# A change to a kernel

A Trainium2 kernel in Tile. Each change is traced through the code before it is run; then its result is given, and at the end why.

## The inputs

From the reference program:

~~~python
D_MODEL = 1024
BATCH = 1
SEQ = 128
DEPTH = 1
DEC_BATCH = 1
DEC_SEQ = 512
PAST_LEN = 128
GRID_W = 64
N_MIXERS = 2
BRANCH_WIDTH = D_MODEL
N_FOURIER_GROUPS = 4
HEAD_DIM = 64
N_HEADS = BRANCH_WIDTH // HEAD_DIM
N_KV_HEADS = 4
GQA_GROUP = N_HEADS // N_KV_HEADS
KV_WIDTH = N_KV_HEADS * HEAD_DIM
WINDOW = 128
BLOCK = 128
ROPE_THETA = 10000.0
EPS = 1e-6
NEG_INF = -1e30
kernel_name = "hybrid_fnet_swa_dit_step"
_drawn_inputs = setup_inputs
def setup_inputs(seed: int = 0) -> dict:
    key = jax.random.key(seed)
    ks = jax.random.split(key, 24)
    f32 = jnp.float32
    D, E = D_MODEL, BRANCH_WIDTH
    nrm = lambda k, shape, s: jax.random.normal(k, shape, f32) * s
    return {
        "x_prompt": nrm(ks[0], (BATCH, SEQ, D), 1.0),
        "x_sample": nrm(ks[1], (DEC_BATCH, DEC_SEQ, D), 1.0),
        "cache_k_l1": nrm(ks[2], (DEC_BATCH, PAST_LEN, N_KV_HEADS, HEAD_DIM), 1.0),
        "cache_v_l1": nrm(ks[3], (DEC_BATCH, PAST_LEN, N_KV_HEADS, HEAD_DIM), 1.0),
        "c": nrm(ks[4], (DEC_BATCH, D), 1.0),
        "c_ctx": nrm(ks[5], (D,), 1.0),
        "norm_w_l0": 1.0 + nrm(ks[6], (D,), 0.02),
        "w_mod_l0": nrm(ks[7], (D, 3 * D), 0.5 * D ** -0.5),
        "b_mod_l0": nrm(ks[8], (3 * D,), 0.02),
        "w_in_l0": nrm(ks[9], (D, 2 * E), D ** -0.5),
        "w_out_l0": nrm(ks[10], (E, D), E ** -0.5),
        "norm_w_l1": 1.0 + nrm(ks[11], (D,), 0.02),
        "w_mod_l1": nrm(ks[12], (D, 3 * D), 0.5 * D ** -0.5),
        "b_mod_l1": nrm(ks[13], (3 * D,), 0.02),
        "w_in_l1": nrm(ks[14], (D, 2 * E + 2 * KV_WIDTH), D ** -0.5),
        "q_norm_w_l1": 1.0 + nrm(ks[15], (HEAD_DIM,), 0.02),
        "k_norm_w_l1": 1.0 + nrm(ks[16], (HEAD_DIM,), 0.02),
        "sink_l1": nrm(ks[17], (N_HEADS,), 0.5),
        "w_out_l1": nrm(ks[18], (E, D), E ** -0.5),
    }
def setup_inputs(seed=0):
    import zlib
    import numpy as np
    out = dict(_drawn_inputs(seed))
    spreads = {}
    factors = {'norm_w_l0': 8.0, 'b_mod_l0': 4.866}
    for name, (base, spread) in spreads.items():
        noise = np.random.default_rng([zlib.crc32(name.encode()), seed]).standard_normal(out[name].shape)
        drawn = base * np.exp(spread * noise) if base else spread * noise
        out[name] = __import__('jax').numpy.asarray(drawn.astype(out[name].dtype))
    for name, factor in factors.items():
        out[name] = (out[name] * factor).astype(out[name].dtype)
    return out
~~~

## The kernel

This version passes the check below.

~~~python
from contextlib import ExitStack
import numpy as np
import concourse.bass as bass
import concourse.tile as tile
from concourse import mybir
from concourse._compat import with_exitstack
F32 = mybir.dt.float32
F32R = mybir.dt.float32r
F16 = mybir.dt.float16
AF = mybir.ActivationFunctionType
ALU = mybir.AluOpType
PSUM = bass.MemoryType.PSUM
P = 128
D = 1024
SL = 512
SC = 128
T = SL + SC
X_SHIFT, X_CTX, X_LAT, X_SIN = 0, 2, 67, 324
X_END = 642
X_COLS = 644
KT = D // P
G = 4
EPS = 1e-6
X_BITS = 8
T_BITS = 23
DESCALE = 2.0 ** -(X_BITS + T_BITS)
BINS = np.concatenate([4 * np.arange(64), 4 * np.arange(64) + 2, 2 * np.arange(128) + 1])
ORDER_L = np.concatenate([BINS, [256], 512 - BINS[1:]])
ORDER_C = np.concatenate([np.arange(64), [64], 128 - np.arange(1, 64)])
ORDER_K = np.concatenate([np.arange(128), [128], 256 - np.arange(1, 128)])
ORDER_E = np.concatenate([256 * g + ORDER_K for g in range(G)])
C_EE, C_EO, C_O0, C_O1, C_CT = 0, 128, 256, 512, 768
C_SEQ = 898
C_COS, C_SIN, C_ALT, C_ODD = 0, 128, 256, 384
C_CH = 896
C_SEL, C_KV, C_MISC = 0, 2, 4
def seq_tables():
    def cs(bins, rows, n):
        ang = 2 * np.pi * ((rows[:, None] * bins[None, :]) % n) / n
        return np.cos(ang), np.sin(ang)
    s = np.arange(128)
    out = np.zeros((P, C_SEQ))
    c, q = cs(4 * np.arange(64), s, 512)
    q[:, 0] = np.where(s % 2 == 0, 1.0, -1.0)
    out[:, C_EE : C_EE + 128] = np.concatenate([c, q], 1)
    c, q = cs(4 * np.arange(64) + 2, s, 512)
    out[:, C_EO : C_EO + 128] = np.concatenate([c, q], 1)
    for base, at in ((0, C_O0), (128, C_O1)):
        c, q = cs(2 * np.arange(128) + 1, s + base, 512)
        out[:, at : at + 256] = np.concatenate([c, q], 1)
    out *= 2.0**T_BITS / np.sqrt(512 * 256.0)
    c, q = cs(np.arange(64), ORDER_C, 128)
    q[:, 0] = np.where(ORDER_C % 2 == 0, 1.0, -1.0)
    out[:, C_CT : C_CT + 128] = np.concatenate([c, q], 1) * (2.0**T_BITS / np.sqrt(128 * 256.0))
    return out
def channel_tables():
    out = np.zeros((P, C_CH))
    k = np.arange(128)
    ang = 2 * np.pi * ((k[:, None] * k[None, :]) % 256) / 256
    out[:, C_COS : C_COS + 128] = np.cos(ang)
    out[:, C_SIN : C_SIN + 128] = -np.sin(ang)
    out[:, C_ALT] = np.where(k % 2 == 0, 1.0, -1.0)
    for g in range(G):
        for row in (g, 4 + g, 32 + g, 36 + g):
            out[row, C_ODD + 128 * g : C_ODD + 128 * g + 128] = np.where(k % 2 == 0, 0.0, -2.0)
    return out.astype(np.float32)
def misc_tables():
    out = np.zeros((P, C_MISC))
    for j in range(4):
        out[32 * j, C_SEL] = 1.0
        out[32 * j + 1, C_SEL + 1] = 1.0
    out[:, C_KV] = 128 / np.sqrt(128 * 256.0)
    out[:, C_KV + 1] = 512 / np.sqrt(512 * 256.0)
    return out.astype(np.float32)
@with_exitstack
def fourier_step(ctx: ExitStack, tc: tile.TileContext, a):
    nc = tc.nc
    ctx.enter_context(tc.manual_schedule(engines={mybir.EngineType.PE, mybir.EngineType.SP}))
    const = ctx.enter_context(tc.tile_pool(name="const", bufs=1))
    xpool = ctx.enter_context(tc.tile_pool(name="xpool", bufs=KT))
    wpool = ctx.enter_context(tc.tile_pool(name="wpool", bufs=7))
    mpool = ctx.enter_context(tc.tile_pool(name="mpool", bufs=4))
    tmp = ctx.enter_context(tc.tile_pool(name="tmp", bufs=2))
    acc_ps = ctx.enter_context(tc.tile_pool(name="acc_ps", bufs=1, space=PSUM))
    side_ps = ctx.enter_context(tc.tile_pool(name="side_ps", bufs=3, space=PSUM))
    p1_cm = tc.tile_pool(name="p1", bufs=1)
    p1 = p1_cm.__enter__()
    def bank(name):
        return side_ps.tile([P, 512], F32, tag="side", name=name)
    small = const.tile([P, 6 * KT + C_MISC + 4 * KT], F32, name="small")
    misc = small[:, 6 * KT : 6 * KT + C_MISC]
    w_mid = small[:, 6 * KT + C_MISC :].rearrange("p (k g) -> p k g", g=G)
    ident = const.tile([P, P], F32, name="ident")
    sel = misc[:, C_SEL : C_SEL + 2]
    H = D // 2
    xn = [p1.tile([P, D], F32, name=f"xn{i}") for i in range(5)]
    for i in (0, 2, 1):
        nc.sync.dma_start(xn[i], a["x_nat"][i])
    for h in range(2):
        nc.sync.dma_start(xn[3][:, H * h : H * h + H], a["x_nat"][3][:, H * h : H * h + H])
    nc.sync.dma_start(small, a["small"])
    wm = {}
    def load_mod(k):
        for q in range(2):
            wm[k, q] = mpool.tile([P, 4, 256], F32, name=f"wm{k}_{q}", tag="wm")
            nc.sync.dma_start(wm[k, q], a["w_mod"][k, :, 4 * q : 4 * q + 4, :])
    load_mod(0)
    nc.sync.dma_start(xn[4], a["x_nat"][4])
    seq_h = const.tile([P, C_SEQ], F16, name="seq_h")
    seq_l = const.tile([P, C_SEQ], F16, name="seq_l")
    for t, src in ((seq_h, a["seq_h"]), (seq_l, a["seq_l"])):
        nc.sync.dma_start(t, src)
    raw, wsplit = {}, {}
    def load_piece(n):
        if n < 48:
            c, k = divmod(n, KT)
            src = a["w_in"][c, k] if c < 4 else a["w_out"][c - 4, k]
            raw[n] = wpool.tile([P, 512], F32, name=f"ws{n}", tag="ws", bufs=5)
            nc.sync.dma_start(raw[n], src)
    def fold_piece(n):
        if n < 16:
            t = raw[n]
            raw[n] = wpool.tile([P, 512], F32, name=f"wf{n}", tag="wf", bufs=2)
            nc.vector.tensor_tensor(raw[n][:, 0:256], t[:, 0:256], t[:, 256:512], op=ALU.add)
            nc.vector.tensor_tensor(raw[n][:, 256:512], t[:, 0:256], t[:, 256:512], op=ALU.subtract)
    def high_piece(n):
        if n < 48:
            hi = wpool.tile([P, 512], F32R, name=f"wh{n}", tag="wh")
            nc.scalar.copy(hi, raw[n])
            wsplit[n] = (hi, None)
    def low_piece(n):
        if n < 48:
            t, hi = raw.pop(n), wsplit[n][0]
            lo = wpool.tile([P, 512], F32R, name=f"wl{n}", tag="wl")
            nc.vector.tensor_tensor(lo, t, hi, op=ALU.subtract)
            wsplit[n] = (hi, lo)
    def split_piece(n):
        fold_piece(n)
        high_piece(n)
        low_piece(n)
    load_piece(0)
    nc.sync.dma_start(ident, a["ident"])
    load_mod(1)
    load_piece(1)
    mhalf = const.tile([P, 2], F32, name="mhalf")
    warm = const.tile([P, 1], F32, name="warm")
    cs = const.tile([P, KT, 32], F32, name="cs")
    b_zero = const.tile([P, 2, X_SIN], F32, name="b_zero")
    mid = const.tile([40, X_SIN], F32R, name="mid")
    w_mid_s = const.tile([P, KT, 2 * G], F32R, name="w_mid_s")
    nc.gpsimd.memset(mhalf, -0.5)
    nc.scalar.activation(warm, mhalf[:, 0:1], AF.Silu)
    nc.gpsimd.memset(cs, 0.0)
    nc.gpsimd.memset(b_zero, 0.0)
    nc.gpsimd.tensor_copy(mid, b_zero[0:40, 0, :])
    nw = small[:, 2 * KT : 3 * KT]
    b_shift = small[:, 3 * KT : 4 * KT]
    b_scale = const.tile([P, KT], F32, name="b_scale")
    nw2 = const.tile([P, KT], F32, name="nw2")
    kv = misc[:, C_KV : C_KV + 2]
    def condition():
        for j in range(2):
            nc.scalar.activation(cs[:, :, j], small[:, j * KT : (j + 1) * KT], AF.Silu)
        nc.gpsimd.tensor_scalar(b_scale, small[:, 4 * KT : 5 * KT], 1.0, None, ALU.add)
        nc.gpsimd.tensor_scalar(nw2, nw, DESCALE, None, ALU.mult)
        nc.gpsimd.tensor_copy(w_mid_s[:, :, 0:G], w_mid)
        nc.gpsimd.tensor_tensor(w_mid_s[:, :, G : 2 * G], w_mid, w_mid_s[:, :, 0:G], op=ALU.subtract)
    ss = const.tile([P, 6], F32, name="ss")
    r256 = const.tile([P, 5], F32, name="r256")
    c1, c0 = 2.0 ** (-2 * X_BITS) / D, EPS * 2.0 ** (-2 * X_BITS)
    junk = p1.tile([P, D], mybir.dt.bfloat16, name="junk")
    def square(i, c0, c1, at):
        nc.scalar.activation(
            junk[:, c0:c1], xn[i][:, c0:c1], AF.Square, accum_out=ss[:, at : at + 1]
        )
    def square_dve(i, at):
        t = p1.tile([P, D], F32, name="squares")
        nc.vector.scalar_tensor_tensor(
            t, xn[i], 1.0, xn[i], ALU.mult, ALU.mult, accum_out=ss[:, at : at + 1]
        )
    v = const.tile([P, 5], F32, name="v")
    def mean(i, at, plus=c0):
        nc.gpsimd.tensor_scalar(v[:, i : i + 1], ss[:, at : at + 1], c1, plus, ALU.mult, ALU.add)
    def rms(i, j):
        cols = slice(i, j, 2)
        nc.gpsimd.tensor_tensor(r256[:, cols], v[:, cols], mhalf[:, 0 : (j - i + 1) // 2], op=ALU.pow)
    fold = {
        n: [p1.tile([P, D], F16, name=f"{n}_{q}") for q in "hl"] for n in ("aa", "ab", "b0", "b1", "c")
    }
    part = {n: p1.tile([P, H], F32, name=n) for n in ("y0", "y1", "b0", "b1", "s0", "s1", "aa", "ab")}
    def at_half(c0, c1):
        return slice(c0 % H, c0 % H + c1 - c0)
    def fold_scale(i, c0, c1, dve=False):
        y, x, r = part[f"y{i}"][:, at_half(c0, c1)], xn[i + 2][:, c0:c1], r256[:, i + 2 : i + 3]
        if dve:
            nc.vector.tensor_scalar(y, x, r, None, ALU.mult)
        else:
            nc.scalar.activation(y, x, AF.Identity, scale=r)
    def fold_pair(i, c0, c1):
        y, b, s = (part[n][:, at_half(c0, c1)] for n in (f"y{i}", f"b{i}", f"s{i}"))
        x, r = xn[i][:, c0:c1], r256[:, i : i + 1]
        nc.vector.scalar_tensor_tensor(s, x, r, y, ALU.mult, ALU.add)
        nc.vector.scalar_tensor_tensor(b, x, r, y, ALU.mult, ALU.subtract)
    def fold_sum(c0, c1):
        to = at_half(c0, c1)
        s0, s1, aa, ab = (part[n][:, to] for n in ("s0", "s1", "aa", "ab"))
        nc.vector.tensor_tensor(aa, s0, s1, op=ALU.add)
        nc.vector.tensor_tensor(ab, s0, s1, op=ALU.subtract)
    NAMES = ("b0", "b1", "aa", "ab")
    def fold_high(c0, c1, names=NAMES):
        for n in names:
            nc.scalar.copy(fold[n][0][:, c0:c1], part[n][:, at_half(c0, c1)])
    def fold_low(c0, c1, names=NAMES):
        for n in names:
            hi, lo = (x[:, c0:c1] for x in fold[n])
            nc.vector.tensor_tensor(lo, part[n][:, at_half(c0, c1)], hi, op=ALU.subtract)
    def fold_ctx(c0, c1):
        hi, lo = (x[:, c0:c1] for x in fold["c"])
        r = r256[:, 4:5]
        nc.scalar.activation(hi, xn[4][:, c0:c1], AF.Identity, scale=r)
        nc.vector.scalar_tensor_tensor(lo, xn[4][:, c0:c1], r, hi, ALU.mult, ALU.subtract)
    sh = const.tile([P, KT, 2], F32, name="sh")
    a2 = const.tile([P, KT, 2], F32, name="a2")
    a8 = const.tile([P, KT, 2], F32, name="a8")
    sh2 = const.tile([P, KT, 2], F32, name="sh2")
    mods = {}
    idle = const.tile([P, 512], F16, name="idle")
    def warm_up(out, n):
        for _ in range(n):
            nc.tensor.matmul(out, idle[:, 0:P], idle, start=True, stop=True)
    def modulate(k):
        pm = bank(f"pm{k}")
        if k == 0:
            warm_up(pm, 9)
        for ko in range(KT):
            j = ko % 4
            if k == 0 and ko == 4:
                warm_up(bank("warm"), 4)
            nc.tensor.matmul(
                pm[32 * j : 32 * j + 32, 0:256], cs[:, ko, :], wm[k, ko // 4][:, j, :],
                start=ko < 4, stop=ko >= 4,
            )
        t = tmp.tile([P, 256], F32, name="part")
        nc.scalar.copy(t, pm[:, 0:256])
        mods[k] = (pm, t)
    def scale_shift(k):
        pm, t = mods.pop(k)
        m = pm[:, 256:260]
        for j in range(2):
            nc.tensor.matmul(
                m[:, 2 * j : 2 * j + 2], t[:, 128 * j : 128 * j + 128], sel, start=True, stop=True
            )
        nc.vector.tensor_scalar(
            a2[:, k, :], m[:, 0:2], b_scale[:, k : k + 1], nw2[:, k : k + 1], ALU.add, ALU.mult
        )
        nc.vector.tensor_scalar(sh[:, k, :], m[:, 2:4], b_shift[:, k : k + 1], None, ALU.add)
        xh = xpool.tile([P, X_COLS], F32R, name=f"xh{k}", tag="ah")
        xl = xpool.tile([P, X_COLS], F32R, name=f"xl{k}", tag="al")
        xs[k] = (xh, xl)
        nc.gpsimd.tensor_tensor(sh2[:, k, :], sh[:, k, :], kv, op=ALU.mult)
        nc.gpsimd.tensor_copy(xh[:, 0:2], sh2[:, k, :])
        nc.gpsimd.tensor_tensor(xl[:, 0:2], sh2[:, k, :], xh[:, 0:2], op=ALU.subtract)
    xs, seqs = {}, {}
    ctx_ps = {}
    def seq_products(k, out, terms):
        kk = slice(P * k, P * k + P)
        jobs = []
        for name, at, width in terms:
            hi, lo = fold[name]
            jobs += [(hi, seq_h, at, width), (lo, seq_h, at, width)]
        jobs += [(fold[name][0], seq_l, at, width) for name, at, width in terms]
        for n, (x_, t_, at, width) in enumerate(jobs):
            nc.tensor.matmul(
                out, x_[:, kk], t_[:, at : at + width], start=n == 0, stop=n == len(jobs) - 1
            )
    def sequence(k):
        pl = bank(f"pl{k}")
        view = pl.rearrange("p (q n) -> p q n", q=2)
        seq_products(k, view[:, :, 128:256], [("b0", C_O0, 256), ("b1", C_O1, 256)])
        seq_products(k, view[:, :, 0:64], [("aa", C_EE, 128)])
        seq_products(k, view[:, :, 64:128], [("ab", C_EO, 128)])
        pc = bank(f"pc{k}")
        seq_products(k, pc[:, 0:130], [("c", C_CT, 130)])
        seqs[k] = (pl, pc)
    def pair(x):
        first = x[:, X_CTX : X_CTX + 65]
        return bass.AP(
            first.tensor, first.offset, [first.ap[0], [X_COLS - X_CTX - 65, 2], first.ap[1]]
        )
    def evacuate(k):
        pl, pc = seqs.pop(k)
        cv = pc[:, 0:130].rearrange("p (q n) -> p q n", q=2)
        sl, sc = a2[:, k, 1:2], a2[:, k, 0:1]
        lat = [x[:, X_LAT : X_LAT + SL] for x in xs[k]]
        ctx = [pair(x) for x in xs[k]]
        nc.scalar.activation(lat[0], pl, AF.Identity, scale=sl)
        nc.scalar.activation(ctx[0], cv, AF.Identity, scale=sc)
        nc.vector.scalar_tensor_tensor(lat[1], pl, sl, lat[0], ALU.mult, ALU.subtract)
        nc.vector.scalar_tensor_tensor(ctx[1], cv, sc, ctx[0], ALU.mult, ALU.subtract)
    accs = {}
    def chunk(c):
        if c not in accs:
            accs[c] = [acc_ps.tile([P, 512], F32, name=f"acc{c}_{f}", tag=f"acc{f}") for f in range(5)]
            if c == 5:
                accs[c].append(bank("acc5_5"))
        return accs[c]
    def three(n, act):
        (wh, wl), (xh, xl) = wsplit[n], act
        return ((wh, xh), (wl, xh), (wh, xl))
    def product_u(n, f):
        c, k = divmod(n, KT)
        cols = slice(0, X_SIN) if f < 2 else slice(X_SIN, X_END)
        acc = chunk(c)[f][:, 0 : cols.stop - cols.start]
        for i, (w_, x_) in enumerate(three(n, xs[k])):
            nc.tensor.matmul(
                acc, w_[:, P * f : P * f + P], x_[:, cols],
                start=k == 0 and i == 0, stop=k == KT - 1 and i == 2,
            )
    def product_mid(k):
        acc = chunk(0)[4][0 : 2 * G, 0:X_SIN]
        for i, x_ in enumerate(xs[k]):
            nc.tensor.matmul(
                acc, w_mid_s[:, k, :], x_[:, 0:X_SIN],
                start=k == 0 and i == 0, stop=k == KT - 1 and i == 1,
            )
    def product(n, f, act, cols=slice(0, SL)):
        c, k = divmod(n, KT)
        acc = chunk(c)[f][:, cols] if cols.start == 0 else chunk(c)[5][:, cols]
        for i, (w_, x_) in enumerate(three(n, act)):
            nc.tensor.matmul(
                acc, w_[:, P * f : P * f + P], x_[:, cols],
                start=k == 0 and i == 0, stop=k == KT - 1 and i == 2,
            )
    def product_ctx(n, act):
        c, k = divmod(n, KT)
        acc = chunk(c)[4]
        for i, (w_, x_) in enumerate(three(n, act)):
            nc.tensor.matmul(
                acc, x_[:, SL:T], w_, start=k == 0 and i == 0, stop=k == KT - 1 and i == 2
            )
    ch_h = const.tile([P, C_CH], F32R, name="ch_h")
    ch_l = const.tile([P, 2 * P], F32R, name="ch_l")
    chs = {}
    def load_channel_tables():
        chs["raw"] = p1.tile([P, C_CH], F32, name="ch")
        nc.sync.dma_start(chs["raw"], a["ch"])
    def split_channel_tables():
        t = chs.pop("raw")
        nc.scalar.copy(ch_h, t)
        nc.vector.tensor_tensor(ch_l, t[:, 0 : 2 * P], ch_h[:, 0 : 2 * P], op=ALU.subtract)
    late = {}
    def open_late():
        p1_cm.__exit__(None, None, None)
        p2 = ctx.enter_context(tc.tile_pool(name="p2", bufs=KT))
        late["xt"] = late["u"] = p2
        late["yl"] = [p2.tile([P, SL], F32, name=f"yl{e}", tag="y") for e in range(KT)]
        late["yc"] = p2.tile([P, KT, SC], F32, name="yc", bufs=1)
    us = {}
    def shift_u(acc):
        dc = acc[:, X_CTX : X_LAT + 1 : X_LAT - X_CTX]
        t = tmp.tile([P, 2], F32, name="dc")[0 : acc.shape[0]]
        nc.vector.tensor_copy(t, acc[:, 0:2])
        nc.vector.tensor_tensor(dc, dc, t, op=ALU.add)
    def split_u(c, f):
        g = 2 * c + f % 2
        if f < 2:
            shift_u(accs[c][f])
            us[g] = [late["u"].tile([P, X_END], F32R, name=f"u{q}{g}", tag="u") for q in "hl"]
        cols = slice(X_CTX, X_SIN) if f < 2 else slice(X_SIN, X_END)
        src = accs[c][f][:, X_CTX:X_SIN] if f < 2 else accs[c][f][:, 0 : X_END - X_SIN]
        hi, lo = (x[:, cols] for x in us[g])
        nc.scalar.copy(hi, src)
        nc.vector.tensor_tensor(lo, src, hi, op=ALU.subtract)
    def split_mid():
        acc = accs[0][4][0 : 2 * G, :]
        shift_u(acc)
        src = acc[:, X_CTX:X_SIN]
        hi, lo = (mid[p : p + 2 * G, X_CTX:X_SIN] for p in (0, 32))
        nc.scalar.copy(hi, src)
        nc.vector.tensor_tensor(lo, src, hi, op=ALU.subtract)
    def transform(out, at, uh, ul, last=True):
        tb = slice(at, at + P)
        nc.tensor.matmul(out, ch_h[:, tb], uh, start=True, stop=False)
        nc.tensor.matmul(out, ch_h[:, tb], ul, start=False, stop=False)
        nc.tensor.matmul(out, ch_l[:, tb], uh, start=False, stop=last)
    def middle(out, g):
        tb = slice(C_ODD + P * g, C_ODD + P * g + P)
        nc.tensor.matmul(out, ch_h[0:40, tb], mid[:, X_CTX:X_SIN], start=False, stop=True)
    def alternate(out, uh, ul):
        tb = slice(C_ALT, C_ALT + P)
        nc.tensor.matmul(out, ch_h[:, tb], uh, start=True, stop=False)
        nc.tensor.matmul(out, ch_h[:, tb], ul, start=False, stop=True)
    def channel(g):
        pa, pb, pe = bank(f"pa{g}"), bank(f"pb{g}"), bank(f"pe{g}")
        uh, ul = us.pop(g)
        cos, sin = slice(X_CTX, X_SIN), slice(X_SIN, X_END)
        w = X_SIN - X_CTX
        transform(pb[:, 0 : X_END - X_SIN], C_SIN, uh[:, sin], ul[:, sin])
        transform(pa[:, 0:w], C_COS, uh[:, cos], ul[:, cos], False)
        middle(pa[:, 0:w], g)
        alternate(pe[:, 0:w], uh[:, cos], ul[:, cos])
        bs = b_zero[:, g % 2, :]
        nc.scalar.copy(bs[:, 66:321], pb[:, 0:255])
        nc.scalar.copy(bs[:, 1:64], pb[:, 255:318])
        y1, y2 = late["yl"][2 * g], late["yl"][2 * g + 1]
        c1, c2 = late["yc"][:, 2 * g, :], late["yc"][:, 2 * g + 1, :]
        nc.vector.tensor_tensor(y1[:, 0:257], pa[:, 65:w], bs[:, 65:w], op=ALU.add)
        nc.vector.tensor_tensor(y2[:, 0:257], pa[:, 65:w], bs[:, 65:w], op=ALU.subtract)
        nc.vector.tensor_tensor(c1[:, 0:65], pa[:, 0:65], bs[:, 0:65], op=ALU.add)
        nc.vector.tensor_tensor(c2[:, 0:65], pa[:, 0:65], bs[:, 0:65], op=ALU.subtract)
        nc.scalar.copy(y1[:, 257:512], y2[:, 1:256])
        nc.scalar.copy(y2[:, 257:512], y1[:, 1:256])
        nc.scalar.copy(y2[0:1, 0:257], pe[0:1, 65:w])
        nc.scalar.copy(y2[0:1, 257:512], pe[0:1, 66:321])
        nc.scalar.copy(c2[0:1, 0:65], pe[0:1, 0:65])
    def mirror_context():
        y1, y2 = late["yc"][:, 0::2, :], late["yc"][:, 1::2, :]
        nc.vector.tensor_copy(y2[:, :, 65:128], y1[:, :, 1:64])
        nc.vector.tensor_copy(y1[:, :, 65:128], y2[:, :, 1:64])
        nc.vector.tensor_copy(y1[0:1, :, 65:128], y1[0:1, :, 1:64])
        nc.vector.tensor_copy(y2[0:1, :, 65:128], y2[0:1, :, 1:64])
    turned = {}
    def turn_copy(c):
        turned[c] = tmp.tile([P, 512], F32, name=f"turn{c}", tag="turn")
        nc.scalar.copy(turned[c], accs[c][4])
    def turn(c):
        pt, t = bank(f"turned{c}"), turned.pop(c)
        for e in range(4):
            nc.tensor.transpose(pt[:, 128 * e : 128 * e + 128], t[:, 128 * e : 128 * e + 128], ident)
        return pt
    rb = const.tile([P, T], F32, name="rb")
    xt, hs = {}, {}
    def spread_rms(i):
        pr = bank(f"pr{i}")
        for j in range(4 * i, min(4 * i + 4, 5)):
            nc.tensor.matmul(
                pr[:, P * (j % 4) : P * (j % 4) + P],
                r256[:, j : j + 1].to_broadcast([P, P]), ident, start=True, stop=True,
            )
        if i == 1:
            nc.scalar.copy(rb[:, SL:T], pr[:, 0:P])
        chs["pr"] = pr
    def spread_rms_copy():
            rt = tmp.tile([P, T], F32, name="rt", tag="t", bufs=4)
            nc.scalar.copy(rt[:, 0:SL], chs.pop("pr"))
            for at, src in (
                (0, rt[:, 0:256:4]), (64, rt[:, 2:256:4]), (128, rt[:, 1:256:2]),
                (256, rt[:, 256:257]), (257, rt[:, 508:256:-4]), (320, rt[:, 510:256:-4]),
                (384, rt[:, 511:256:-2]),
            ):
                nc.gpsimd.tensor_copy(rb[:, at : at + src.shape[-1]], src)
    def load_tokens(k):
        xt[k] = late["xt"].tile([P, T], F32, name=f"xt{k}", tag="xt")
        nc.sync.dma_start(xt[k], a["x_t"][k])
    def plain(k):
        hh = xpool.tile([P, X_COLS], F32R, name=f"hh{k}", tag="ah")
        hl = xpool.tile([P, X_COLS], F32R, name=f"hl{k}", tag="al")
        t1 = tmp.tile([P, T], F32, name="t1", tag="t", bufs=4)
        for j, cols in ((1, slice(0, SL)), (0, slice(SL, T))):
            s, b = a8[:, k, j : j + 1], sh[:, k, j : j + 1]
            nc.vector.scalar_tensor_tensor(
                t1[:, cols], xt[k][:, cols], s, rb[:, cols], ALU.mult, ALU.mult
            )
            nc.scalar.activation(hh[:, cols], t1[:, cols], AF.Identity, bias=b)
            nc.vector.scalar_tensor_tensor(
                hl[:, cols], t1[:, cols], b, hh[:, cols], ALU.add, ALU.subtract
            )
        hs[k] = (hh, hl)
    ys, zs = {}, {}
    def silu_z(c):
        for f in range(4):
            zs[f] = tmp.tile([P, SL], F32, name=f"z{f}", tag="t", bufs=4)
            nc.scalar.activation(zs[f], accs[c][f], AF.Silu)
    def mix(c, f):
        y = late["yl"][4 * (c - 2) + f]
        nc.vector.tensor_tensor(y, y, zs[f], op=ALU.mult)
    def mix_ctx(c):
        pt = turn(c)
        zc = tmp.tile([P, 4, SC], F32, name="zc", tag="turn")
        nc.scalar.activation(zc.rearrange("p e n -> p (e n)"), pt, AF.Silu)
        y = late["yc"][:, 4 * (c - 2) : 4 * (c - 2) + 4, :]
        nc.vector.tensor_tensor(y, y, zc, op=ALU.mult)
    def split_y(e):
        yh = xpool.tile([P, X_COLS], F32R, name=f"yh{e}", tag="ah")
        yl = xpool.tile([P, X_COLS], F32R, name=f"yl{e}", tag="al")
        for src, cols in ((late["yl"][e], slice(0, SL)), (late["yc"][:, e, :], slice(SL, T))):
            nc.scalar.copy(yh[:, cols], src)
            nc.vector.tensor_tensor(yl[:, cols], src, yh[:, cols], op=ALU.subtract)
        ys[e] = (yh, yl)
    gate = const.tile([P, KT], F32, name="gate")
    ones = const.tile([P, P], F32, name="ones")
    ones_r = const.tile([P, P], F32R, name="ones_r")
    nc.gpsimd.memset(ones, 1.0)
    nc.gpsimd.tensor_copy(ones_r, ones)
    gacc, xc, wg = {}, {}, {}
    def load_gate(ko):
        wg[ko] = mpool.tile([P, D], F32, name=f"wg{ko}", tag="wm")
        nc.sync.dma_start(wg[ko], a["w_gate"][ko])
    def gate_products(ko):
        w = wg.pop(ko)
        if ko == 0:
            for n in range(2):
                for j in range(2):
                    gacc[j, n] = late["u"].tile([P, X_END], F32, name=f"gacc{j}{n}", tag="u")[:, 0:512]
                    nc.gpsimd.memset(gacc[j, n], 0.0)
                    nc.sync.dma_start(gacc[j, n][0:1, :], a["b_gate"][:, 512 * n : 512 * n + 512])
                xc[n] = late["u"].tile([P, X_END], F32, name=f"xc{n}", tag="u")[:, 0:512]
                nc.sync.dma_start(xc[n], a["x_nat"][4][:, 512 * n : 512 * n + 512])
        for n in range(2):
            for j in range(2):
                t = gacc[j, n]
                nc.vector.scalar_tensor_tensor(
                    t, w[:, 512 * n : 512 * n + 512], cs[:, ko, j : j + 1], t, ALU.mult, ALU.add
                )
    gb = {}
    def split_gates():
        for n in range(2):
            hi = tmp.tile([P, 512], F32R, name=f"gh{n}", tag="g")
            lo = tmp.tile([P, 512], F32R, name=f"gl{n}", tag="g")
            nc.scalar.copy(hi, gacc[0, n])
            nc.vector.tensor_tensor(lo, gacc[0, n], hi, op=ALU.subtract)
            gb[n] = (hi, lo)
    def gates():
        pg = bank("pg")
        for d in range(KT):
            nc.tensor.matmul(
                pg[:, d : d + 1], gacc[1, d // 4][:, P * (d % 4) : P * (d % 4) + P], ones[:, 0:1],
                start=True, stop=True,
            )
        nc.vector.tensor_copy(gate, pg[:, 0:KT])
        for n in range(2):
            pb = bank(f"pgb{n}")
            hi, lo = gb[n]
            nc.tensor.matmul(pb, ones_r, hi, start=True, stop=False)
            nc.tensor.matmul(pb, ones_r, lo, start=False, stop=True)
            gb[n] = late["u"].tile([P, X_END], F32, name=f"gb{n}", tag="u")[:, 0:512]
            nc.scalar.copy(gb[n], pb)
    def finish(c, f, cols=slice(0, SL)):
        d = 4 * (c - 4) + f
        w = cols.stop - cols.start
        o = tmp.tile([P, SL], F32, name="o", tag="t", bufs=4)
        nc.vector.scalar_tensor_tensor(
            o[:, 0:w], accs[c][f if cols.start == 0 else 5][:, cols], gate[:, d : d + 1], xt[d][:, cols], ALU.mult, ALU.add
        )
        nc.sync.dma_start(a["out_l"][P * d : P * d + P, cols], o[:, 0:w])
    def finish_ctx(c):
        o = tmp.tile([P, 512], F32, name="oc", tag="t", bufs=4)
        nc.vector.tensor_tensor(o, accs[c][4], gb[c - 4], op=ALU.mult)
        nc.vector.tensor_tensor(o, o, xc[c - 4], op=ALU.add)
        nc.sync.dma_start(a["out_c"][:, 512 * (c - 4) : 512 * (c - 4) + 512], o)
    early = ExitStack()
    early.enter_context(
        tc.manual_schedule(
            engines={mybir.EngineType.Activation, mybir.EngineType.DVE, mybir.EngineType.Pool}
        )
    )
    square(0, 0, D, 0)
    mean(0, 0)
    nc.gpsimd.memset(idle, 0.0)
    square(2, 0, D, 2)
    mean(2, 2)
    rms(0, 3)
    square_dve(1, 1)
    mean(1, 1)
    square(3, 0, H, 3)
    mean(3, 3)
    square(3, H, D, 5)
    mean(3, 5, v[:, 3:4])
    rms(1, 4)
    condition()
    fold_scale(0, 0, P, True)
    fold_pair(0, 0, P)
    fold_scale(1, 0, P, True)
    fold_pair(1, 0, P)
    fold_sum(0, P)
    fold_high(0, P)
    fold_low(0, P)
    modulate(0)
    square(4, 0, D, 4)
    mean(4, 4)
    rms(4, 5)
    fold_ctx(0, 2 * P)
    load_mod(2)
    load_piece(2)
    fold_scale(0, P, 2 * P, True)
    fold_pair(0, P, 2 * P)
    fold_scale(1, P, 2 * P, True)
    sequence(0)
    scale_shift(0)
    split_piece(0)
    evacuate(0)
    spread_rms(0)
    fold_scale(0, 2 * P, H)
    fold_scale(1, 2 * P, H)
    fold_pair(1, P, 2 * P)
    fold_sum(P, 2 * P)
    fold_high(P, 2 * P)
    fold_low(P, 2 * P)
    fold_pair(0, 2 * P, H)
    hooks = {}
    def at(n, i, fn, *args):
        hooks.setdefault((n, i), []).append((fn, args))
    def tile_cols(k, m=2):
        return P * k, P * k + P * m
    for n in range(48):
        at(n, 0, load_piece, n + 3 if n < 8 else n + 4)
        if n == 8:
            at(n, 0, load_piece, 11)
        if n > 7:
            at(n, 1, split_piece, n + 2)
    for n in range(KT):
        k = n + 1
        t = n + 2 - n % 2
        if n > 0:
            at(n, 0, low_piece, n + 1)
            if t < KT and n % 2:
                at(n, 0, fold_high, *tile_cols(t - 1 + 1))
        if k < KT:
            if n == 0:
                at(n, 0, fold_piece, 1)
                at(n, 0, high_piece, 1)
            at(n, 0, modulate, k)
            if k + 2 < KT:
                at(n, 0, load_mod, k + 2)
            if n == 0:
                at(n, 0, low_piece, 1)
            at(n, 1, sequence, k)
            at(n, 1, scale_shift, k)
            if n == 0:
                at(n, 1, spread_rms_copy)
                at(n, 1, fold_pair, 1, 2 * P, H)
            at(n, 1, evacuate, k)
            if n == 0:
                at(n, 1, fold_sum, *tile_cols(2))
                at(n, 1, fold_high, *tile_cols(2))
                at(n, 1, fold_low, *tile_cols(2))
            at(n, 1, fold_piece, n + 2)
            at(n, 1, high_piece, n + 2)
        at(n, 4, product_mid, n)
    for n in (1, 3):
        at(n, 2, fold_scale, 0, *tile_cols(n + 3))
        at(n, 2, fold_scale, 1, *tile_cols(n + 3))
        at(n + 1, 1, fold_pair, 0, *tile_cols(n + 3))
        at(n + 1, 1, fold_pair, 1, *tile_cols(n + 3))
        at(n + 1, 2, fold_sum, *tile_cols(n + 3))
        at(n + 1, 2, fold_high, *tile_cols(n + 3))
        at(n + 1, 3, fold_low, *tile_cols(n + 3))
    at(0, 3, fold_ctx, 2 * P, H)
    at(1, 3, fold_ctx, H, D)
    at(7, 2, split_piece, 9)
    at(3, 5, spread_rms, 1)
    def plain_scale():
        nc.gpsimd.tensor_scalar(a8, a2, 2.0**-X_BITS / DESCALE, None, ALU.mult)
    at(3, 0, load_channel_tables)
    at(5, 5, split_channel_tables)
    at(7, 5, open_late)
    at(7, 5, plain_scale)
    for k in range(KT):
        at(9 + k, 5, load_tokens, k)
        at(14 + k, 2, plain, k)
    for c in range(2):
        n = 8 * c + 8
        for f in range(4):
            at(n, 0, split_u, c, f)
    at(9, 0, split_mid)
    for g in range(G):
        at(17 + 2 * g, 2, channel, g)
    at(23, 3, mirror_context)
    for ko in range(KT):
        at(22 + ko, 5, load_gate, ko)
        at(24 + ko, 3, gate_products, ko)
    at(34, 2, split_gates)
    at(37, 2, gates)
    for c in (2, 3):
        n = 8 * c + 8
        at(n, 0, silu_z, c)
        at(n, 0, turn_copy, c)
        for f in range(4):
            at(n, 1, mix, c, f)
            at(n + 1 + f, 0, split_y, 4 * (c - 2) + f)
        at(n, 3, mix_ctx, c)
    for f in range(4):
        at(40, 0, finish, 4, f)
    at(40, 0, finish_ctx, 4)
    def run(n, i):
        for fn, args in hooks.get((n, i), ()):
            fn(*args)
    whole, halves = (slice(0, SL),), (slice(0, SL // 2), slice(SL // 2, SL))
    acts = {2: hs, 3: hs, 4: ys, 5: ys}
    for n in range(44):
        c, k = divmod(n, KT)
        if n == 8:
            early.close()
        for i in range(5):
            run(n, i)
            if i < 4 and c < 2:
                product_u(n, i)
            elif i < 4:
                for cols in halves if c == 5 and i == 3 else whole:
                    product(n, i, acts[c][k], cols)
        if c > 1:
            product_ctx(n, acts[c][k])
        run(n, 5)
    last = range(44, 48)
    for n in last:
        if n in raw:
            split_piece(n)
    for n in last:
        product_ctx(n, ys[n % KT])
    finish_ctx(5)
    for f in range(4):
        for cols in whole if f < 3 else halves:
            for n in last:
                product(n, f, ys[n % KT], cols)
            finish(5, f, cols)
def layout(x_prompt, x_sample, c, c_ctx, norm_w, w_mod, b_mod, w_in, w_out):
    f = lambda v: np.asarray(v)
    xs, xp = f(x_sample)[0], f(x_prompt)[0][ORDER_C]
    col = lambda v: f(v).reshape(KT, P).T
    b = f(b_mod)
    wm = f(w_mod).reshape(KT, P, 3, D)
    ss = np.stack([wm[:, :, 1], wm[:, :, 0]], 2).reshape(KT, P, 2, KT, P)
    ss = ss.transpose(3, 1, 0, 2, 4).reshape(KT, P, KT, 2 * P)
    order_u = ORDER_E.reshape(2, 2, 2, P).transpose(0, 2, 1, 3).reshape(D)
    order_in = np.concatenate([order_u, D + ORDER_E])
    cat = np.ascontiguousarray
    seq = seq_tables()
    seq_h = seq.astype(np.float16)
    return {
        "small": cat(
            np.concatenate(
                [
                    col(c_ctx), col(f(c)[0]), col(norm_w), col(b[:D]), col(b[D : 2 * D]),
                    col(b[2 * D :]), misc_tables(),
                    f(w_in)[:, 128:D:256].reshape(KT, P, G).transpose(1, 0, 2).reshape(P, KT * G),
                ],
                1,
            )
        ),
        "x_nat": cat(np.concatenate([xs, xp]).reshape(5, P, D)),
        "x_t": cat(np.concatenate([xs[ORDER_L], xp]).T.reshape(KT, P, T)),
        "w_mod": cat(ss),
        "w_gate": cat(wm[:, :, 2]),
        "b_gate": cat(b[2 * D :].reshape(1, D)),
        "w_in": cat(f(w_in)[:, order_in].reshape(KT, P, 4, 512).transpose(2, 0, 1, 3)),
        "w_out": cat(f(w_out)[ORDER_E].reshape(KT, P, 2, 512).transpose(2, 0, 1, 3)),
        "seq_h": seq_h,
        "seq_l": (seq - seq_h).astype(np.float16),
        "ch": channel_tables(),
        "ident": np.eye(P, dtype=np.float32),
    }
def kernel(
    x_prompt, x_sample, c, c_ctx, norm_w_l0, w_mod_l0, b_mod_l0, w_in_l0, w_out_l0, **unused
):
    import concourse.bacc as bacc
    from concourse.bass_utils import run_bass_kernel_spmd as run
    arrays = layout(
        x_prompt, x_sample, c, c_ctx, norm_w_l0, w_mod_l0, b_mod_l0, w_in_l0, w_out_l0
    )
    nc = bacc.Bacc("TRN2", target_bir_lowering=False, num_devices=1)
    args, maps = {}, {}
    for name, v in arrays.items():
        maps[f"in_{name}"] = v
        args[name] = nc.dram_tensor(
            f"in_{name}", v.shape, mybir.dt.from_np(v.dtype), kind="ExternalInput"
        ).ap()
    args["out_l"] = nc.dram_tensor("out_l", (D, SL), F32, kind="ExternalOutput").ap()
    args["out_c"] = nc.dram_tensor("out_c", (SC, D), F32, kind="ExternalOutput").ap()
    with tile.TileContext(nc) as tc:
        fourier_step(tc, args)
    r = run(nc, [maps], core_ids=[0]).results[0]
    y_sample = np.empty((1, SL, D), np.float32)
    y_sample[0, ORDER_L] = r["out_l"].T
    y_prompt = np.empty((1, SC, D), np.float32)
    y_prompt[0, ORDER_C] = r["out_c"]
    return y_prompt, y_sample, None, None
~~~

## The check

Each version is built for the chip and then run in the instruction-level simulator with its race detector on. The run must end, and the outputs must be finite and agree with the reference within bounds. A version can fail by a data race, a semaphore race, a deadlock, NaN or inf, wrong values, a read of memory that it has not written, or a refusal by the build. The simulator fills memory that was never written with NaN and refuses most reads of bytes that still belong to an earlier tile. Tile gives a tile its slot at its first write; tiles of one tag take their slots in the order in which the code first writes them, while other ready work may be reordered; a deadlock over slots is found when the kernel is built. The race detector takes semaphore waits and drains, with what follows from them, as order. Queue order serves between TensorE's matmuls and transposes, except in the row-tile case below; on another engine it does not order a compute instruction's write after an earlier compute instruction's read, whatever the distance. It also counts as data races, when nothing orders them, two engines on one PSUM bank and 32-partition quadrant, reads included; two matmuls from different row tiles of one tiling mode into one bank and quadrant; and two Pool instructions in which different Q7 cores both read or both write the same 16 partitions, the cores being counted from each operand's start partition. A wait on an engine's compute instruction covers its earlier compute instructions. Most reads of SBUF or PSUM bytes last written under another tensor's name are refused, padding included.

## Change 1, to the kernel above

~~~diff
--- before.py
+++ after.py
@@ -99,6 +99,8 @@
     for h in range(2):
         nc.sync.dma_start(xn[3][:, H * h : H * h + H], a["x_nat"][3][:, H * h : H * h + H])
     nc.sync.dma_start(small, a["small"])
+    seq_h = const.tile([P, C_SEQ], F16, name="seq_h")
+    seq_l = const.tile([P, C_SEQ], F16, name="seq_l")
     wm = {}
     def load_mod(k):
         for q in range(2):
@@ -106,10 +108,7 @@
             nc.sync.dma_start(wm[k, q], a["w_mod"][k, :, 4 * q : 4 * q + 4, :])
     load_mod(0)
     nc.sync.dma_start(xn[4], a["x_nat"][4])
-    seq_h = const.tile([P, C_SEQ], F16, name="seq_h")
-    seq_l = const.tile([P, C_SEQ], F16, name="seq_l")
-    for t, src in ((seq_h, a["seq_h"]), (seq_l, a["seq_l"])):
-        nc.sync.dma_start(t, src)
+    nc.sync.dma_start(seq_h, a["seq_h"])
     raw, wsplit = {}, {}
     def load_piece(n):
         if n < 48:
@@ -139,9 +138,10 @@
         high_piece(n)
         low_piece(n)
     load_piece(0)
-    nc.sync.dma_start(ident, a["ident"])
+    nc.sync.dma_start(seq_l, a["seq_l"])
     load_mod(1)
     load_piece(1)
+    nc.sync.dma_start(ident, a["ident"])
     mhalf = const.tile([P, 2], F32, name="mhalf")
     warm = const.tile([P, 1], F32, name="warm")
     cs = const.tile([P, KT, 32], F32, name="cs")
@@ -306,12 +306,13 @@
         return accs[c]
     def three(n, act):
         (wh, wl), (xh, xl) = wsplit[n], act
-        return ((wh, xh), (wl, xh), (wh, xl))
-    def product_u(n, f):
+        return ((wh, xh), (wh, xl), (wl, xh))
+    def product_u(n, f, passes=range(3)):
         c, k = divmod(n, KT)
         cols = slice(0, X_SIN) if f < 2 else slice(X_SIN, X_END)
         acc = chunk(c)[f][:, 0 : cols.stop - cols.start]
-        for i, (w_, x_) in enumerate(three(n, xs[k])):
+        for i in passes:
+            w_, x_ = three(n, xs[k])[i]
             nc.tensor.matmul(
                 acc, w_[:, P * f : P * f + P], x_[:, cols],
                 start=k == 0 and i == 0, stop=k == KT - 1 and i == 2,
@@ -568,8 +569,8 @@
     mean(3, 5, v[:, 3:4])
     rms(1, 4)
     condition()
-    fold_scale(0, 0, P, True)
-    fold_pair(0, 0, P)
+    fold_scale(0, 0, H, True)
+    fold_pair(0, 0, H)
     fold_scale(1, 0, P, True)
     fold_pair(1, 0, P)
     fold_sum(0, P)
@@ -579,24 +580,39 @@
     square(4, 0, D, 4)
     mean(4, 4)
     rms(4, 5)
-    fold_ctx(0, 2 * P)
     load_mod(2)
     load_piece(2)
-    fold_scale(0, P, 2 * P, True)
-    fold_pair(0, P, 2 * P)
-    fold_scale(1, P, 2 * P, True)
+    fold_ctx(0, P)
+    scale_shift(0)
     sequence(0)
-    scale_shift(0)
-    split_piece(0)
+    fold_piece(0)
+    fold_scale(1, P, 2 * P)
+    high_piece(0)
     evacuate(0)
-    spread_rms(0)
-    fold_scale(0, 2 * P, H)
+    low_piece(0)
     fold_scale(1, 2 * P, H)
     fold_pair(1, P, 2 * P)
     fold_sum(P, 2 * P)
     fold_high(P, 2 * P)
     fold_low(P, 2 * P)
-    fold_pair(0, 2 * P, H)
+    fold_ctx(P, 2 * P)
+    for i in range(3):
+        for f in range(4):
+            product_u(0, f, (i,))
+    fold_piece(1)
+    high_piece(1)
+    modulate(1)
+    sequence(1)
+    scale_shift(1)
+    fold_pair(1, 2 * P, H)
+    low_piece(1)
+    evacuate(1)
+    fold_sum(2 * P, H)
+    fold_high(2 * P, H)
+    fold_low(2 * P, H)
+    product_mid(0)
+    fold_piece(2)
+    high_piece(2)
     hooks = {}
     def at(n, i, fn, *args):
         hooks.setdefault((n, i), []).append((fn, args))
@@ -608,51 +624,41 @@
             at(n, 0, load_piece, 11)
         if n > 7:
             at(n, 1, split_piece, n + 2)
-    for n in range(KT):
+    for n in range(1, KT):
         k = n + 1
-        t = n + 2 - n % 2
-        if n > 0:
-            at(n, 0, low_piece, n + 1)
-            if t < KT and n % 2:
-                at(n, 0, fold_high, *tile_cols(t - 1 + 1))
+        at(n, 0, low_piece, n + 1)
         if k < KT:
-            if n == 0:
-                at(n, 0, fold_piece, 1)
-                at(n, 0, high_piece, 1)
             at(n, 0, modulate, k)
-            if k + 2 < KT:
-                at(n, 0, load_mod, k + 2)
-            if n == 0:
-                at(n, 0, low_piece, 1)
-            at(n, 1, sequence, k)
-            at(n, 1, scale_shift, k)
-            if n == 0:
-                at(n, 1, spread_rms_copy)
-                at(n, 1, fold_pair, 1, 2 * P, H)
-            at(n, 1, evacuate, k)
-            if n == 0:
-                at(n, 1, fold_sum, *tile_cols(2))
-                at(n, 1, fold_high, *tile_cols(2))
-                at(n, 1, fold_low, *tile_cols(2))
-            at(n, 1, fold_piece, n + 2)
-            at(n, 1, high_piece, n + 2)
+            if k + 1 < KT:
+                at(n, 0, load_mod, k + 1)
+            at(n, 2, scale_shift, k)
+            at(n, 2, sequence, k)
+            at(n, 2, fold_piece, n + 2)
+            at(n, 2, evacuate, k)
+            at(n, 2, high_piece, n + 2)
         at(n, 4, product_mid, n)
     for n in (1, 3):
-        at(n, 2, fold_scale, 0, *tile_cols(n + 3))
-        at(n, 2, fold_scale, 1, *tile_cols(n + 3))
-        at(n + 1, 1, fold_pair, 0, *tile_cols(n + 3))
-        at(n + 1, 1, fold_pair, 1, *tile_cols(n + 3))
-        at(n + 1, 2, fold_sum, *tile_cols(n + 3))
-        at(n + 1, 2, fold_high, *tile_cols(n + 3))
-        at(n + 1, 3, fold_low, *tile_cols(n + 3))
-    at(0, 3, fold_ctx, 2 * P, H)
-    at(1, 3, fold_ctx, H, D)
-    at(7, 2, split_piece, 9)
-    at(3, 5, spread_rms, 1)
+        at(n - 1, 5, fold_scale, 0, *tile_cols(n + 3))
+        at(n - 1, 5, fold_scale, 1, *tile_cols(n + 3))
+        at(n, 0, fold_pair, 0, *tile_cols(n + 3))
+        at(n, 1, fold_pair, 1, *tile_cols(n + 3))
+        at(n, 2, fold_high, *tile_cols(n + 3), ("b0", "b1"))
+        at(n + 1, 0, fold_sum, *tile_cols(n + 3))
+        at(n + 1, 0, fold_low, *tile_cols(n + 3), ("b0", "b1"))
+        at(n + 1, 1, fold_high, *tile_cols(n + 3), ("aa", "ab"))
+        at(n + 1, 1, fold_low, *tile_cols(n + 3), ("aa", "ab"))
+    at(1, 0, fold_ctx, 2 * P, H)
+    at(2, 2, fold_ctx, H, D)
+    at(6, 2, fold_piece, 9)
+    at(6, 2, high_piece, 9)
+    at(7, 2, low_piece, 9)
+    at(8, 2, spread_rms, 0)
+    at(8, 2, spread_rms_copy)
+    at(9, 2, spread_rms, 1)
     def plain_scale():
         nc.gpsimd.tensor_scalar(a8, a2, 2.0**-X_BITS / DESCALE, None, ALU.mult)
     at(3, 0, load_channel_tables)
-    at(5, 5, split_channel_tables)
+    at(6, 5, split_channel_tables)
     at(7, 5, open_late)
     at(7, 5, plain_scale)
     for k in range(KT):
@@ -689,12 +695,13 @@
     acts = {2: hs, 3: hs, 4: ys, 5: ys}
     for n in range(44):
         c, k = divmod(n, KT)
-        if n == 8:
+        if n == 0:
             early.close()
         for i in range(5):
             run(n, i)
             if i < 4 and c < 2:
-                product_u(n, i)
+                if n:
+                    product_u(n, i)
             elif i < 4:
                 for cols in halves if c == 5 and i == 3 else whole:
                     product(n, i, acts[c][k], cols)
~~~

### Trace

1. Hunks in order.
- `seq_h`/`seq_l` tiles are declared earlier. Their DMAs split: `seq_h` after `xn[4]`, `seq_l` after `load_piece(0)`, `ident` after `load_piece(1)`.
- `three` swaps its second and third passes, and `product_u` takes `passes`.
- Early prologue: the x0 fold covers 0:H at once. `fold_ctx` is cut to P. `scale_shift(0)` precedes `sequence(0)`. Product 0, modulation 1, sequence 1, evacuate 1, the fold of 2P:H, `product_mid(0)` and pieces 1 and 2 move in.
- Hooks run over `range(1, KT)`, with shifted positions. `load_mod(k + 1)` replaces `k + 2`.
- `spread_rms` goes to trips 8 and 9, and `split_channel_tables` to (6,5).
- `early.close()` moves to n == 0, and the loop skips `product_u` at n = 0.

2. Do the early tables exist before use? `sequence(0)` reads `seq_h` and `seq_l`, both loaded before it in program text. `ident` is first read by `spread_rms(0)` at (8,2). All three are loaded under their own names.

3. Accumulation after the swap. Pass i = 0 stays `(wh, xh)` with `start=k == 0 and i == 0`. For n = 0 the early loop issues i = 0 for f = 0..3, then i = 1, then i = 2. Each f is its own tile `acc0_f`, a bank each, so one start clears no other group's bits. All twelve matmuls are issued once, because the main loop has `if n:`. At k = 7, i = 2 still carries the stop. `product` and `product_ctx` enumerate the new order and still use each pair once.

4. Fold coverage, first half.
- `fold_scale(0, 0, H, True)` and `fold_pair(0, 0, H)` write y0, b0 and s0 for all 512 columns. This replaces the removed calls on P:2P and 2P:H.
- For x1: y1 gets 0:P, P:2P, then 2P:H. `fold_pair(1, ...)` covers 0:P, P:2P, 2P:H. Sum, high and low follow each.
- Context columns: 0:P before `sequence(0)`, P:2P before `sequence(1)`, 2P:H at (1,0) before `sequence(2)` at (1,2), and H:D at (2,2) before `sequence(4)` at (3,2).

5. Fold coverage, second half. n = 1 gives columns 4P:6P: scale at (0,5), pairs at (1,0) and (1,1), high of b at (1,2), sum and low of b at (2,0), high and low of aa/ab at (2,1). `sequence(4)` comes at (3,2). n = 3 gives 6P:8P and ends at (4,1); `sequence(6)` comes at (5,2). Could rewriting `part` columns 0:2P destroy values still wanted? The earlier `fold_low` calls are earlier in program text, and Tile tracks the write after read. Each half's b is split before its next pair overwrites it.

6. Weight pieces.
- Raw loads: 0, 1, 2 early, then n+3 for n = 0..7, giving 3..10; trip 8 adds 12 and 11.
- Fold and high: 0, 1, 2 early; 3..8 at (n,2) for n = 1..6; 9 also at (6,2); from n = 8, `split_piece(n + 2)` starts at 10.
- Low: 0 and 1 early; n+1 for n = 1..7 gives 2..8; 9 at (7,2).
- No piece is missing or doubled, and each low is emitted before its product.
- `wf` has two slots. At (6,2) wf8 and wf9 are both live, while wf7's last reader `low_piece(7)` sits at (6,0). In the prologue `fold_piece(2)` follows `low_piece(1)`. No wait there depends on later work.
- `ws` (5 slots) and `wh`/`wl` (7) hold at most about four live pieces.

7. `wm` slots. Four tiles hold two k values. `load_mod(2)` follows `modulate(0)`. At trip n, `modulate(n + 1)` precedes `load_mod(n + 2)`, which needs wm of k = n, consumed in the previous trip. n = 5 loads 7 and `modulate(7)` runs at n = 6. The SP queue never waits on something behind itself.

8. Does the prologue deadlock on its manually ordered engines?
- PE: pm0, warm, pl0 fill three side slots. pc0 needs warm's or pm0's, and warm has no reader while pm0's last reader is the DVE part of `scale_shift(0)`, now ahead of `sequence(0)`.
- Product 0 needs `low_piece(0)` and `evacuate(0)`, both ahead of it on DVE and ACT.
- pm1 takes a freed slot. pl1 and pc1 need two more, released by `evacuate(0)`.
- ACT: `evacuate(0)`, `fold_scale(1, 2 * P, H)`, `fold_high(P, 2 * P)`, context, `high_piece(1)`, then the pm1 copy. `high_piece(1)` needs DVE's `fold_piece(1)`, which follows only context low and earlier work.
- DVE: `scale_shift(1)` waits for PE, which first does product 0 and `sequence(1)`; every input of those is earlier on DVE. `evacuate(1)` follows. No cycle.

9. Trips 1 to 6. pm(k) is opened at (n,0) and held over two product groups to (n,2). `scale_shift(k)` comes first there, then pl and pc, with the prior pair freed by `evacuate(k - 1)` emitted one trip earlier. Three slots suffice. `xs[k]` is set at trip k−1 and read at trip k by `product_u` and `product_mid`. `product_mid` runs 0 early, then 1..7, so only k = 0 starts the bank.

10. Closing `early` at n = 0 frees ACT, DVE and Pool to be reordered from trip 0. Could that invert a slot order? Tiles of one tag keep code order for first writes; side and acc tiles are first written by PE, which stays manual. Data dependencies, semaphores and bank order are Tile's. In `wf` the next fold waits only on an earlier low, and that low's inputs do not depend on the later fold.

11. Late RMS. `spread_rms(0)` at (8,2) sets `chs["pr"]`, and `spread_rms_copy` at the same point pops it before `spread_rms(1)` at (9,2) sets it again. r256, ident and rb are in `const`, so closing p1 at (7,5) does not touch them. `rt` uses tag "t", whose next user `t1` comes at 14. The first `rb` read is `plain(0)` at (14,2), after columns 0:512 and 512:640 are written.

12. p1's end. `split_channel_tables` at (6,5) still precedes `open_late` at (7,5). All fold and context work ends by (6,2). Nothing reads p1 afterwards.

13. Legality. `fold_scale(1, P, 2 * P)` moves from DVE to ACT with the pointer scale already used elsewhere; its SBUF operands are legal. Pool gains no PSUM operand.

14. Weighing. No missing writer, doubled accumulation or circular wait appears. The riskiest new access is `sequence(1)` in the manual prologue, taking pl1 and pc1 beside live pm1; `evacuate(0)` ahead of it closes that. The remaining doubt is the scheduler's freedom from trip 0. The forecast is a pass.

Verdict before the run: it passes the check (chance of passing: 88 in 100).

### Result

The version passed the check.

## Why change 1 passed

A near version read memory that it had not written, or went out of bounds:

~~~text
RuntimeError: Attempt to read data for sbuf tensor c_h_137 (id: 41) accessed memory that's uninitialized
~~~

From that version to this one:

~~~diff
--- before.py
+++ after.py
@@ -102,6 +102,4 @@
     seq_h = const.tile([P, C_SEQ], F16, name="seq_h")
     seq_l = const.tile([P, C_SEQ], F16, name="seq_l")
-    nc.sync.dma_start(seq_h, a["seq_h"])
-    nc.sync.dma_start(xn[4], a["x_nat"][4])
     wm = {}
     def load_mod(k):
@@ -110,5 +108,6 @@
             nc.sync.dma_start(wm[k, q], a["w_mod"][k, :, 4 * q : 4 * q + 4, :])
     load_mod(0)
-    nc.sync.dma_start(seq_l, a["seq_l"])
+    nc.sync.dma_start(xn[4], a["x_nat"][4])
+    nc.sync.dma_start(seq_h, a["seq_h"])
     raw, wsplit = {}, {}
     def load_piece(n):
@@ -140,4 +139,5 @@
         low_piece(n)
     load_piece(0)
+    nc.sync.dma_start(seq_l, a["seq_l"])
     load_mod(1)
     load_piece(1)
@@ -572,14 +572,13 @@
     fold_scale(0, 0, H, True)
     fold_pair(0, 0, H)
-    fold_high(0, P, ("b0",))
+    fold_scale(1, 0, P, True)
+    fold_pair(1, 0, P)
+    fold_sum(0, P)
+    fold_high(0, P)
+    fold_low(0, P)
+    modulate(0)
     square(4, 0, D, 4)
     mean(4, 4)
     rms(4, 5)
-    fold_scale(1, 0, P, True)
-    fold_pair(1, 0, P)
-    fold_sum(0, P)
-    fold_high(0, P, ("b1", "aa", "ab"))
-    fold_low(0, P)
-    modulate(0)
     load_mod(2)
     load_piece(2)
@@ -633,9 +632,9 @@
             if k + 1 < KT:
                 at(n, 0, load_mod, k + 1)
-            at(n, 1, scale_shift, k)
-            at(n, 1, sequence, k)
-            at(n, 1, fold_piece, n + 2)
-            at(n, 1, evacuate, k)
-            at(n, 1, high_piece, n + 2)
+            at(n, 2, scale_shift, k)
+            at(n, 2, sequence, k)
+            at(n, 2, fold_piece, n + 2)
+            at(n, 2, evacuate, k)
+            at(n, 2, high_piece, n + 2)
         at(n, 4, product_mid, n)
     for n in (1, 3):
@@ -649,6 +648,6 @@
         at(n + 1, 1, fold_high, *tile_cols(n + 3), ("aa", "ab"))
         at(n + 1, 1, fold_low, *tile_cols(n + 3), ("aa", "ab"))
-    at(1, 2, fold_ctx, 2 * P, H)
-    at(4, 2, fold_ctx, H, D)
+    at(1, 0, fold_ctx, 2 * P, H)
+    at(2, 2, fold_ctx, H, D)
     at(6, 2, fold_piece, 9)
     at(6, 2, high_piece, 9)
@@ -697,5 +696,5 @@
     for n in range(44):
         c, k = divmod(n, KT)
-        if n == 8:
+        if n == 0:
             early.close()
         for i in range(5):
~~~

The version holds because every column block of the context fold is written before the matmuls that read it. `sequence(k)` runs `seq_products(k, pc[:, 0:130], [("c", C_CT, 130)])`, which reads columns 128k to 128k+128 of `c_h` and `c_l`. Columns 0:128 and 128:256 come from `fold_ctx(0, P)` and `fold_ctx(P, 2 * P)` in the prologue. Columns 256:512 come from `at(1, 0, fold_ctx, 2 * P, H)`, ahead of `sequence(2)` at (1,2). Columns 512:1024 come from `at(2, 2, fold_ctx, H, D)`, ahead of `sequence(4)` at (3,2).

The near version had `at(1, 2, fold_ctx, 2 * P, H)` with `at(n, 1, sequence, k)`, so `sequence(2)` was emitted first and read columns 256:384 of `c_h` unwritten. Its `at(4, 2, fold_ctx, H, D)` was also late for `sequence(4)` at (3,1). The message names `c_h`, not the reader; `sequence(2)` is likely, being first in code order. Tile can order a read only after a write already emitted. The rule that decides, no read before a write, comes from the check and the message.

The trace in hindsight. The forecast was right. Step 4 decided it: it matched the context column blocks with their sequences, including "2P:H at (1,0) before `sequence(2)` at (1,2)" and (2,2) before `sequence(4)` at (3,2), which is where the near version broke. Recounts of the weight pieces, `wm` loads, side slots and hook positions agree with the code. Step 14 ranked bank slots at `sequence(1)` as the riskiest access; the near run points to the context fold instead. Step 10 leaned on the stated slot rule and on Tile's tracking; the result settles its doubt about closing `early` at n == 0 for the check, not for a chip.

To carry over. When hooks that fill a tile by column blocks move relative to the hooks that read it, list for each block the trip and position of its write and of its first read, and check that the write is emitted first.
